# A change to a kernel

A Trainium2 kernel in raw Bass. Each change is traced through the code before it is run; then its result is given, and at the end why.

## The inputs

From the reference program:

~~~python
D_MODEL = 1024
BATCH = 1
SEQ = 512
DEPTH = 2
GRID_W = 64
CTX_LEN = 256
EPS = 1e-6
ROPE_BASE = 10000.0
NEG_INF = -1e30
D_MIX = D_MODEL
GROUP_W = D_MIX // 4
MLA_HEADS = 4
MLA_NOPE = 64
MLA_ROPE = 32
MLA_V = GROUP_W // MLA_HEADS
MLA_Q_RANK = D_MODEL // 4
MLA_KV_RANK = D_MODEL // 8
Q_BLOCK = 128
FN_W = GROUP_W
FN_GROUPS = 4
NA_HEADS = 4
NA_HD = GROUP_W // NA_HEADS
NA_WIN_H = 8
NA_WIN_W = 16
NA_QCOL = 16
NA_KCOL = NA_QCOL + NA_WIN_W
CV_W = GROUP_W
CV_K = 31
D_FF = 4 * D_MODEL
IN_WIDTHS = (MLA_Q_RANK, MLA_KV_RANK, MLA_ROPE, GROUP_W, GROUP_W, GROUP_W, FN_W, 2 * CV_W)
D_IN = MLA_Q_RANK + MLA_KV_RANK + MLA_ROPE + 3 * GROUP_W + FN_W + 2 * CV_W
kernel_name = "hybrid_mla_fnet_natten_conformer_dit"
_drawn_inputs = setup_inputs
def setup_inputs(seed: int = 0) -> dict:
    key = jax.random.key(seed)
    ks = iter(jax.random.split(key, 32))
    def nrm(shape, scale):
        return jax.random.normal(next(ks), shape, jnp.float32) * scale
    def gain(shape):
        return 1.0 + nrm(shape, 0.05)
    L = DEPTH
    return {
        "x": nrm((BATCH, SEQ, D_MODEL), 1.0),
        "c": nrm((BATCH, D_MODEL), 1.0),
        "ctx": nrm((BATCH, CTX_LEN, D_MODEL), 1.0),
        "c_ctx": nrm((D_MODEL,), 1.0),
        "w_mod": nrm((L, D_MODEL, 6 * D_MODEL), 0.5 * D_MODEL ** -0.5),
        "b_mod": nrm((L, 6 * D_MODEL), 0.01),
        "norm1_g": gain((L, D_MODEL)),
        "norm2_g": gain((L, D_MODEL)),
        "w_in": nrm((L, D_MODEL, D_IN), D_MODEL ** -0.5),
        "mla_q_norm": gain((L, MLA_Q_RANK)),
        "mla_w_uq": nrm((L, MLA_Q_RANK, MLA_HEADS * (MLA_NOPE + MLA_ROPE)), MLA_Q_RANK ** -0.5),
        "mla_kv_norm": gain((L, MLA_KV_RANK)),
        "mla_w_ukv": nrm((L, MLA_KV_RANK, MLA_HEADS * (MLA_NOPE + MLA_V)), MLA_KV_RANK ** -0.5),
        "na_rpb": nrm((L, NA_HEADS, 2 * NA_WIN_H - 1, 2 * NA_WIN_W - 1), 0.5),
        "cv_w_dw": nrm((L, CV_K, CV_W), CV_K ** -0.5),
        "cv_b_dw": nrm((L, CV_W), 0.01),
        "cv_ln_g": gain((L, CV_W)),
        "cv_ln_b": nrm((L, CV_W), 0.01),
        "w_out": nrm((L, D_MIX, D_MODEL), D_MIX ** -0.5),
        "w_ff1": nrm((L, D_MODEL, D_FF), D_MODEL ** -0.5),
        "w_ff2": nrm((L, D_FF, D_MODEL), D_FF ** -0.5),
        "final_g": gain((D_MODEL,)),
    }
def setup_inputs(seed=0):
    import zlib
    import numpy as np
    out = dict(_drawn_inputs(seed))
    spreads = {}
    factors = {'ctx': 3.145,
     'b_mod': 2.688,
     'norm1_g': 5.208,
     'mla_q_norm': 8.0,
     'mla_w_uq': 2.798,
     'mla_kv_norm': 8.0,
     'na_rpb': 7.895,
     'cv_b_dw': 8.0,
     'cv_ln_g': 7.353,
     'cv_ln_b': 8.0}
    for name, (base, spread) in spreads.items():
        noise = np.random.default_rng([zlib.crc32(name.encode()), seed]).standard_normal(out[name].shape)
        drawn = base * np.exp(spread * noise) if base else spread * noise
        out[name] = __import__('jax').numpy.asarray(drawn.astype(out[name].dtype))
    for name, factor in factors.items():
        out[name] = (out[name] * factor).astype(out[name].dtype)
    return out
~~~

## The kernel

This version passes the check below. Parts that the changes do not touch are left out, as marked.

~~~python
from contextlib import ExitStack
import concourse.bass as bass
from concourse import mybir
F32 = mybir.dt.float32
F32R = mybir.dt.float32r
ACT = mybir.ActivationFunctionType
ALU = mybir.AluOpType
AX_X = mybir.AxisListType.X
P = 128
D = 1024
KT = D // P
LAT, CTX = 512, 256
T = LAT + CTX
LAYERS = 2
ROWS, COLS = 8, 64
HEADS = 4
HD = 64
FFC = 4
TAPS, HALO = 31, 15
CTX0 = HALO + LAT + HALO
PADW = CTX0 + CTX + 2 * HALO
CONVW = PADW - 2 * HALO
# ... lines 23 to 27 left out
PB, PG1, PG2, PQN, PKVN, PCW, PCB, PLG, PLB = 0, 48, 56, 64, 66, 67, 129, 131, 133
PL = 135
PC = LAYERS * PL
PF = PC + 2 * KT
PE_ = PF + KT
NPAR = PE_ + 1
# ... lines 34 to 39 stand in the diff
    for i in range(16):
        order += [("in", 0, i)] + m0[2 * i:2 * i + 2]
    order += [("out", 0, i) for i in range(8)]
    m1 = [("mod", 1, c, s) for c in range(12) for s in range(4)]
    for j in range(FFC):
        k = 12 * j
# ... lines 46 to 68 left out
def trunk(nc, x, panels, par, w_uq, w_ukv, bias, rope, dft, dft_ch, out):
    ctx = ExitStack()
    with ctx:
        base = (nc.sbuf_base + 31) // 32 * 32
        places = {}
        def at(name, shape, dt, offset):
            places[name] = offset
            return nc.alloc_sbuf_tensor_at(name, shape, dt, offset=base + offset)
        top = [0]
        def new(name, shape, dt=F32, size=None):
            n = 4
            for s in shape[1:]:
                n *= s
            o = top[0]
            top[0] += ((size or n) + 31) // 32 * 32
            return at(name, shape, dt, o)
        ROW = T * 4
        X = new("X", [P, KT, T])
        HHI = new("HHI", [P, KT, T], F32R)
        HLO = new("HLO", [P, KT, T], F32R)
        CHI = new("CHI", [P, KT, T], F32R)
        CLO = new("CLO", [P, KT, T], F32R)
        RAW = new("RAW", [P, RAWS, 1024])
        WLO = at("WLO", [P, RAWS, 1024], F32R, places["RAW"])
        WHI = new("WHI", [P, RAWS, 1024], F32R)
        YPAD = new("YPAD", [P, 2, PADW])
        NAQ = new("NAQ", [P, 2, T])
        NAK = new("NAK", [P, 2, T])
# ... lines 97 to 103 stand in the diff
        PAR = new("PAR", [P, NPAR])
        MODT = new("MODT", [P, LAYERS, 48, 2])
        AC = new("AC", [P, LAYERS, 2, KT, 2])
        CW = new("CW", [P, KT, P], F32R)
        CSILU = new("CSILU", [P, KT, 2])
        MODROW = new("MODROW", [P, 512])
        MT = new("MT", [P, 4, 2])
        NMX = new("NMX", [P, 2, 24])
        SUM = new("SUM", [P, 2, 24])
        RIN = new("RIN", [P, 2, 24])
        assert base + top[0] <= nc.sbuf_usable_end, (base + top[0], nc.sbuf_usable_end)
        h0 = places["HHI"]
        QT = at("QT", [P, HEADS, T], F32, h0)
        KTT = at("KTT", [P, HEADS, T], F32, h0 + 4 * ROW)
        VM = at("VM", [P, 6, 256], F32, h0 + 8 * ROW)
        VN = at("VN", [P, 9, 256], F32, h0 + 10 * ROW)
        PEXP = at("PEXP", [P, 3, T], F32, h0 + 13 * ROW)
        DFT = at("DFT", [P, 2, 1024], F32, h0 + 13 * ROW)
        c0, l0 = places["CHI"], places["CLO"]
        QA = at("QA", [P, 2, T], F32, l0)
        WUQ = at("WUQ", [P, 2, 512], F32, l0 + 2 * ROW)
# ... lines 125 to 131 stand in the diff
        SQQ = at("SQQ", [P, 2, T], F32, c0 + 2 * ROW)
        AB = [at("AB0", [P, 6, 256], F32, c0 + 2 * ROW), at("AB1", [P, 6, 256], F32, l0 + 2 * ROW)]
# ... lines 134 to 140 stand in the diff
        HT = at("HT", [P, 2, T], F32, places["NAK"])
        SQ = at("SQ", [P, 2, T], F32, places["CACC"])
        RELU = at("RELU", [P, 2, T], F32, places["NAQ"])
        SQF = at("SQF", [P, 2, T], F32, places["NAK"])
        PTM = [at("PTM0", [P, 6, LAT], F32, places["NAQ"]), at("PTM1", [P, 6, LAT], F32, places["BM"])]
        CTMP = at("CTMP", [P, T], F32, places["CS"])
        OUTT = at("OUTT", [P, 2, LAT], F32, places["NAK"])
        PS = ctx.enter_context(nc.psum_tensor("PS", [P, 8 * 512], F32))
        G = [PS[:, 0:1024], PS[:, 1024:2048]]
        bank = [PS[:, 512 * b:512 * (b + 1)] for b in range(8)]
        STAT = PS[:, 2048:2048 + T]
        MODACC, MODTP = bank[7], bank[6]
        def sem(name):
# ... lines 154 to 160 stand in the diff
        mod_row, mod_tp, mod_part, mod_done = (
            sem(n) for n in ("mod_row", "mod_tp", "mod_part", "mod_done"))
        ac_ready = sem("ac_ready")
        sq_ready, sq_used, ln_done, rstd_ready, xn_ready, hhi_ready, hlo_ready = (
            sem(n) for n in
            ("sq_ready", "sq_used", "ln_done", "rstd_ready", "xn_ready", "hhi_ready",
             "hlo_ready"))
# ... lines 168 to 177 stand in the diff
        (mean_done, cen_done, csq_done, var_done, cln_done, crstd_done, cn_done) = per_layer(
            "mean_done", "cen_done", "csq_done", "var_done", "cln_done", "crstd_done", "cn_done")
        def per_att(n):
            return [[sem(f"{n}_{a}_l{k}") for a in ("na", "mla")] for k in L2]
        (s_ready, s_bias, nm_ready, exp_done, ri_ready, pn_ready, t_ready, pt_ready, pt_used) = (
            per_att(n) for n in ("s_ready", "s_bias", "nm_ready", "exp_done", "ri_ready", "pn_ready", "t_ready",
                                 "pt_ready", "pt_used"))
        hid_hi, hid_lo = per_layer("hid_hi", "hid_lo")
        out_ready, out_sent = sem("out_ready"), [sem("out_sent0"), sem("out_sent1")]
        def pcol(l, c, n=1):
            return PAR[:, l * PL + c:l * PL + c + n]
# ... lines 189 to 193 left out
        G_IN = [0]
        JOBS = [["kn0", "kn1", "kn2", "kn3", "vm0", "vm1", "q0", "q1", "q2", "q3", "vn0", "vn1", "vn2"]
# ... lines 196 to 200 left out
        G_IN.append(G_FF[0] + 64)
        G_JOB.append(G_IN[1] + 16)
# ... lines 203 to 206 left out
        def units(l, a):
# ... lines 208 to 211 left out
            return [u for h in range(HEADS) for u in
                    [(h, q, False) for q in range(4)] + ([(h, q, True) for q in range(2)] if l == 0 else [])]
        def n_att(l):
            return len(units(l, 0)), len(units(l, 1))
        S_RING, T_RING, P_RING = [3, 2], [2, 1], 3
        def s_at(a, u, n):
            return PS[:, (512, 1024)[a] * (u % S_RING[a]):][:, 0:n]
        def t_at(a, u, n):
# ... lines 220 to 226 stand in the diff
        block = ctx.enter_context(nc.Block())
        @block.sync
        def _(sp):
            def load(i, p, n):
                sp.dma_start(RAW[:, i, :], panels[p, :, :]).then_inc(raw_in[i], 16)
# ... lines 232 to 255 left out
            sp.dma_start(CS[64:P, :], rope).then_inc(rope_in[0], 16)
            sp.dma_start(BM[:], bias[0]).then_inc(bias_in[0], 16)
            stream(RAWS, P_IN[0] + 8 - RAWS)
            for l in L2:
# ... lines 260 to 262 left out
                sp.dma_start(WUQ[:], w_uq[l]).then_inc(wu_in[l], 16)
                sp.dma_start(WUKV[:], w_ukv[l]).then_inc(wu_in[l], 16)
                stream(P_IN[l] + 8, P_FF[l] + 6 - P_IN[l] - 8)
                if l == 0:
                    sp.wait_ge(cat_lo[0], 8)
                    sp.dma_start(BM[:], bias[1]).then_inc(bias_in[1], 16)
                    sp.dma_start(CS[64:P, :], rope).then_inc(rope_in[1], 16)
# ... lines 270 to 276 left out
        def _(act):
# ... lines 278 to 285 left out
            def square(k, kt, w, n):
                act.wait_ge(g_free[n % 2], n // 2 + 1)
# ... lines 288 to 295 left out
            def modulate(k, l, n, w):
                act.wait_ge(ac_ready, 2 * l + n + 1)
                for kt in range(KT):
# ... lines 299 to 301 left out
                    for v, (a, b) in enumerate(spans(w)):
# ... lines 303 to 305 left out
                        last = act.activation(HHI[:, kt, a:b], XN[:, kt % 2, a:b], ACT.Identity, bias=sh, scale=ac)
                    last.then_inc(hhi_ready, 1)
            def cat_tile(l, f, pieces):
                if f:
                    act.wait_ge(cat_lo[l], f)
                c = CAT_ORDER[f]
                for a, b, src, func, kw, perm in pieces:
                    for dst in (CTMP[:, a:b], CHI[:, c, a:b]):
                        if perm:
                            dst = dst.rearrange("p (c r) -> p c r", r=ROWS)
                        last = act.activation(dst, src, func, **kw)
# ... lines 317 to 323 stand in the diff
                    act.wait_ge(nm_ready[l][a], u + 1)
                    if u >= P_RING:
                        act.wait_ge(t_ready[l][a], u - P_RING + 1)
                    act.activation(PEXP[:, u % P_RING, 0:n], s_at(a, u, n), ACT.Exp, bias=NMX[:, a, u:u + 1],
                                   scale=(1.0, MLA_SCALE)[a], accum_out=SUM[:, a, u:u + 1]).then_inc(
                        exp_done[l][a], 1)
                def turned(u):
                    h, q, c = us[u]
                    act.wait_ge(t_ready[l][a], u + 1)
                    if a == 0:
                        n = CTX if c else LAT
                        if u >= P_RING:
                            act.wait_ge(pt_used[l][a], u - P_RING + 1)
                        dst = PTN[:, u % P_RING, 0:n // P, :]
                        src = t_at(a, u, n).rearrange("p (t q) -> p t q", q=P)
                    else:
                        n = CTX if c else T
# ... lines 341 to 346 left out
                def finish(hh):
                    act.wait_ge(pt_used[l][a], (hh + 1) * (len(us) // 2 if a == 0 else 4 if l == 0 else 2))
                    pieces = [(0, LAT, av_at(a, 0), ACT.Copy, {}, False)]
                    if l == 0:
                        pieces.append((LAT, T, av_at(a, 1)[:, 0:CTX], ACT.Copy, {}, False))
                    cat_tile(l, f + hh, pieces)
# ... lines 353 to 359 stand in the diff
                    if 0 <= s - lag < len(us):
# ... lines 361 to 369 stand in the diff
                    for a, b in spans(w):
# ... lines 371 to 387 stand in the diff
                split_hi(p, p)
            act.wait_ge(x_in, 16)
            for c in range(4):
                for s in range(4):
                    p = 4 * c + s
# ... lines 393 to 399 left out
            for l in L2:
# ... lines 401 to 404 left out
                for idx, (kind, i) in enumerate(IN_STEPS[l]):
# ... lines 406 to 411 left out
                    tile, n = TILES[i], G_IN[l] + i
# ... lines 413 to 417 left out
                    free = g_free[n % 2]
                    ct = int(tile[-1]) if tile[-1].isdigit() else 0
                    if tile[0] == "a":
                        act.activation(CACC[:, ct, 0:wt], src, ACT.Copy).then_inc(free, 1)
                    elif tile[0] == "g":
                        if ct:
                            act.wait_ge(glu_done[l], 1)
                        act.activation(SIG[:, 0:wt], src, ACT.Sigmoid).then_inc(free, 1)
                    elif tile == "kv":
# ... lines 427 to 434 left out
                    if tile == "f0":
                        act.wait_ge(kv_stat[l], 1)
                        act.activation(RKV[:], STAT, ACT.Ln, bias=EPSC, scale=1.0 / 128).then_inc(kv_ln[l], 1)
                        act.wait_ge(kv_ln[l], 1)
                        act.activation(RKV[:], RKV[:], ACT.Exp, scale=-0.5).then_inc(kv_rstd[l], 1)
                    if tile == "nq0":
                        act.wait_ge(q_stat[l], 1)
                        rq = SQQ[:, 0, 0:w]
                        act.activation(rq, STAT[:, 0:w], ACT.Ln, bias=EPSC, scale=1.0 / 256).then_inc(q_ln[l], 1)
                        act.wait_ge(q_ln[l], 1)
# ... lines 445 to 448 left out
                for h in range(HEADS):
                    last = act.activation(KTT[64:96, h, :], KRT[64:96, :], ACT.Copy)
                last.then_inc(kt_ready[l], 1)
                for i, job in enumerate(JOBS[l]):
                    n = G_JOB[l] + i
                    if job[:2] == "ab":
                        continue
                    act.wait_ge(job_done, JD[l] + i + 1)
                    j = int(job[-1])
                    free = g_free[n % 2]
                    if job[:2] == "kn":
                        act.activation(KTT[0:64, j, :], G[n % 2][0:64, 0:T], ACT.Copy).then_inc(free, 1)
                    elif job[0] == "q":
                        act.activation(QT[0:64, j, 0:w], G[n % 2][0:64, 0:w], ACT.Copy).then_inc(q_nope[l], 1)
                    else:
# ... lines 464 to 469 stand in the diff
                    act.dma_start(DFT[:, s % 2, :], dft[s]).then_inc(dft_in[l][s % 2], 16)
                for ct in range(2):
                    n = G_DFT[l] + ct
                    act.wait_ge(job_done, JD[l] + len(JOBS[l]) + ct + 1)
# ... lines 474 to 480 stand in the diff
                for m in range(KT):
                    split_hi((P_OUT[l] + m + AHEAD) % RAWS, P_OUT[l] + m + AHEAD)
                    if m:
                        square(k, m - 1, w, G_OUT[l] + m - 1)
                square(k, KT - 1, w, G_OUT[l] + KT - 1)
                rstd(k, w)
                modulate(k, l, 1, w)
                def chunk(l, j, last_chunk):
                    w = T if l == 0 else LAT
                    steps = FF_STEPS[l]
                    for idx, (kind, i) in enumerate(steps):
# ... lines 492 to 501 left out
                        if i < KT:
# ... lines 503 to 505 left out
                            act.activation(RELU[:, i % 2, 0:w], G[n % 2][:, 0:w], ACT.Relu).then_inc(
                                g_free[n % 2], 1)
                            act.wait_ge(g_free[n % 2], j * KT + (n // 2 + 1))
# ... lines 509 to 519 left out
        def _(pe):
            def three(dst, wk, k_slot, hi, lo, kt, w, start, stop):
                wcol = slice(wk * P, (wk + 1) * P)
                for wt, xt, first, last in ((WHI, hi, True, False), (WHI, lo, False, False), (WLO, hi, False, True)):
                    for a, b in spans(w):
                        mm = pe.matmul(dst[:, a:b], wt[:, k_slot, wcol], xt[:, kt, a:b], start=start and first,
                                       stop=stop and last)
# ... lines 527 to 551 left out
            def attention(l, a):
                us = units(l, a)
                per = len(us) // 2
                def scores(u):
# ... lines 556 to 558 left out
                    q0 = (LAT if c else 0) + q * P
                    if a == 0:
                        hp = slice(HD * (h % 2), HD * (h % 2) + HD)
                        lhs = NAQ[hp, h // 2, q0:q0 + P]
                        keys = [(0, LAT, T)] if c else [(0, WINDOW0[q], WINDOW0[q] + 256), (256, LAT, T)]
                        src = [(o, NAK[hp, h // 2, x0:x1]) for o, x0, x1 in keys]
                    else:
                        lhs = QT[0:96, h, q0:q0 + P]
# ... lines 567 to 572 left out
                def turn(u):
                    h, q, c = us[u]
                    n = (CTX if c else (LAT, T)[a]) // P
                    pe.wait_ge(pn_ready[l][a], u + 1)
                    if u >= T_RING[a]:
                        pe.wait_ge(pt_ready[l][a], u - T_RING[a] + 1)
                    tp = t_at(a, u, n * P)
                    for t in range(n):
                        mm = pe.transpose(tp[:, t * P:(t + 1) * P], PEXP[:, u % P_RING, t * P:(t + 1) * P], IDENT[:])
                    mm.then_inc(t_ready[l][a], 1)
                def values(u):
# ... lines 584 to 590 stand in the diff
                        tiles = {0: [0, 1], 1: [6, 7], 2: [7, 8], 3: [2, 3]}[q] + [4, 5]
                    dst = av_at(0, int(c))[HD * (h % 2):HD * (h % 2) + HD, q * P:(q + 1) * P]
                    for t, vt in enumerate(tiles):
                        mm = pe.matmul(dst, VN[:, vt, HD * h:HD * h + HD], PTN[:, u % P_RING, t, :],
                                       start=(t == 0), stop=(t == len(tiles) - 1))
                    mm.then_inc(pt_used[l][0], 1)
                def values_head(u):
# ... lines 598 to 601 left out
                    if h >= 2:
                        pe.wait_ge(cat_hi[l], 7)
                    tiles = [4, 5] if c else range(6)
                    n = CTX if c else LAT
                    src = PTC[:, h % 2, :, :] if c else PTM[h % 2]
                    dst = av_at(1, int(c))[HD * (h % 2):HD * (h % 2) + HD, 0:n]
                    for t, vt in enumerate(tiles):
                        mm = pe.matmul(dst, VM[:, vt, HD * h:HD * h + HD], src[:, t, :], start=(t == 0),
                                       stop=(t == len(tiles) - 1))
                    mm.then_inc(pt_used[l][1], 1)
                la, lb = 2, 3
# ... lines 613 to 628 stand in the diff
                        mm = pe.matmul(STAT[:, a:b], ONES[:], CACC[:, ct, a + s:b + s], start=(ct == 0), stop=(ct == 1))
                mm.then_inc(mean_done[l], 1)
            def conv_variance(l):
                w = T if l == 0 else LAT
                for ct in range(2):
                    pe.wait_ge(csq_done[l], ct + 1)
# ... lines 635 to 641 stand in the diff
                for s in range(4):
                    p = 4 * c + s
                    pe.wait_ge(lo_done, p + 1)
                    if s == 0 and c:
                        pe.wait_ge(mod_row, c)
                    mm = mod_panel(p % RAWS, s)
# ... lines 648 to 651 left out
            for l in L2:
                w = T if l == 0 else LAT
                k = 2 * l
                for idx, (kind, i) in enumerate(IN_STEPS[l]):
# ... lines 656 to 664 left out
                    n = G_IN[l] + i
                    if n >= 2:
                        pe.wait_ge(g_free[n % 2], n // 2)
                    wt = width(l, TILES[i])
# ... lines 669 to 675 left out
                    if TILES[i] == "q1":
                        pe.wait_ge(*in_sq(l, "kv"))
                        for a, b in spans(T):
                            mm = pe.matmul(STAT[:, a:b], ONES[:], RKV[:, a:b], start=True, stop=True)
                        mm.then_inc(kv_stat[l], 1)
                    if TILES[i] == "f1":
                        pe.wait_ge(*in_sq(l, "q1"))
                        pe.wait_ge(kv_ln[l], 1)
                        for ct in range(2):
                            for a, b in spans(w):
                                mm = pe.matmul(STAT[:, a:b], ONES[:], SQQ[:, ct, a:b], start=(ct == 0), stop=(ct == 1))
# ... lines 687 to 692 stand in the diff
                    n = G_JOB[l] + i
                    j = int(job[-1])
                    pe.wait_ge(g_free[n % 2], n // 2)
                    dst = G[n % 2]
                    if job[:2] == "kn":
                        for a, b in spans(T):
                            mm = pe.matmul(dst[0:64, a:b], WUKV[:, 64 * j:64 * j + 64], KVA[:, a:b], start=True, stop=True)
                    elif job[:2] == "vm":
# ... lines 701 to 703 left out
                    elif job[0] == "q":
# ... lines 705 to 710 left out
                    elif job[:2] == "vn":
# ... lines 712 to 716 left out
                                                  IDENT[:])
                    else:
                        if j == 0:
                            pe.wait_ge(const_in, 16)
                        for ct in range(2):
# ... lines 722 to 727 stand in the diff
                for s in range(4):
                    pe.wait_ge(dft_in[l][s % 2], 16 * (s // 2 + 1))
                    for ct in range(2):
                        for cs in range(2):
                            mm = pe.matmul(G[(n + ct) % 2][:, 0:LAT], AB[ct][:, s, cs * P:(cs + 1) * P],
                                           DFT[:, s % 2, cs * 512:(cs + 1) * 512], start=(s == 0 and cs == 0),
                                           stop=(s == 3 and cs == 1))
                        if l == 1 and s == 3:
                            mm.then_inc(job_done, 1)
                    if l == 0 or s < 3:
                        mm.then_inc(dft_used[l], 1)
                if l == 0:
                    pe.wait_ge(dft_in[l][0], 48)
                    for ct in range(2):
                        for s in range(2):
                            for cs in range(2):
                                mm = pe.matmul(G[(n + ct) % 2][:, LAT:T], AB[ct][:, 4 + s, cs * P:(cs + 1) * P],
# ... lines 745 to 753 stand in the diff
                    p, n = P_OUT[l] + m, G_OUT[l] + m
                    pe.wait_ge(lo_done, p + 1)
                    pe.wait_ge(g_free[n % 2], n // 2)
                    for f, kt in enumerate(CAT_ORDER):
                        if m == 0:
# ... lines 759 to 765 left out
                def chunk(l, j, last_chunk):
                    w = T if l == 0 else LAT
                    steps = FF_STEPS[l]
                    for idx, (kind, i) in enumerate(steps):
# ... lines 770 to 779 left out
                        pe.wait_ge(g_free[n % 2], j * 8 + n // 2)
# ... lines 781 to 801 left out
        def _(dve):
# ... lines 803 to 806 left out
            def mod_finish(l, c, cc):
# ... lines 808 to 810 left out
                for v in range(2):
                    last = dve.tensor_tensor(MT[:, :, v], tp[:, :, v], b, ALU.add)
                last.then_inc(mod_part, 1)
                dve.wait_ge(mod_part, c + 1)
                for v in range(2):
                    last = dve.tensor_tensor(MODT[:, l, bass.ds(4 * cc, 4), v], tp[:, :, 2 + v], MT[:, :, v], ALU.add)
                last.then_inc(mod_done, 1)
            def coef(l, n):
                for v in range(2):
                    last = dve.scalar_tensor_tensor(AC[:, l, n, :, v], MODT[:, l, (SC1, SC2)[n]:(SC1, SC2)[n] + KT, v], 1.0,
                                                    pcol(l, (PG1, PG2)[n], KT), ALU.add, ALU.mult)
                last.then_inc(ac_ready, 1)
            def normalize(k, w):
                dve.wait_ge(rstd_ready, k + 1)
                for kt in range(KT + 1):
                    if kt < KT:
                        if kt >= 2:
                            dve.wait_ge(hhi_ready, KT * k + kt - 1)
                        dve.tensor_tensor(XN[:, kt % 2, 0:w], X[:, kt, 0:w], RSTD[:, 0:w], ALU.mult).then_inc(
# ... lines 830 to 835 left out
            def cat_low(l, f):
                w = T if l == 0 else LAT
                c = CAT_ORDER[f]
                dve.wait_ge(cat_hi[l], f + 1)
                dve.tensor_tensor(CLO[:, c, 0:w], CTMP[:, 0:w], CHI[:, c, 0:w].bitcast(F32), ALU.subtract).then_inc(
                    cat_lo[l], 1)
            def residual(l, m, n, gate, w):
                for v, (a, b) in enumerate(spans(w)):
                    last = dve.scalar_tensor_tensor(X[:, m, a:b], G[n % 2][:, a:b], MODT[:, l, gate + m, v:v + 1],
                                                    X[:, m, a:b], ALU.mult, ALU.add)
                last.then_inc(g_free[n % 2], 1)
            def attention(l, a):
                us = units(l, a)
                per = len(us) // 2
                def maxima(u):
                    h, q, c = us[u]
                    n = CTX if c else (LAT, T)[a]
                    dve.wait_ge(s_ready[l][a], u + 1)
                    S = s_at(a, u, n)
                    if a == 0 and not c:
                        dve.tensor_tensor(S[:, 0:256], S[:, 0:256], BM[:, VARIANT[q], h, :], ALU.add).then_inc(
# ... lines 857 to 860 left out
                    else:
                        dve.tensor_reduce(RIN[:, a, u:u + 1], S, AX_X, ALU.max, negate=True).then_inc(s_bias[l][1], 1)
                        dve.wait_ge(s_bias[l][1], u + 1)
                        dve.tensor_scalar(NMX[:, a, u:u + 1], RIN[:, a, u:u + 1], MLA_SCALE, None, ALU.mult).then_inc(
                            nm_ready[l][a], 1)
                def norm(u):
                    h, q, c = us[u]
                    n = CTX if c else (LAT, T)[a]
# ... lines 869 to 872 left out
                    dve.tensor_scalar(pr, pr, RIN[:, a, u:u + 1], None, ALU.mult).then_inc(pn_ready[l][a], 1)
                if a == 0:
                    dve.wait_ge(bias_in[l], 16)
                for s in range(len(us) + 5):
                    if s < len(us):
                        maxima(s)
# ... lines 879 to 887 stand in the diff
                for ct in range(2):
                    for a, b in spans(w):
                        s = 0 if a == 0 else CTX0 - LAT
                        y = CACC[:, ct, a + s:b + s]
                        last = dve.scalar_tensor_tensor(y, STAT[:, a:b], -1.0 / 256, y, ALU.mult, ALU.add)
                    last.then_inc(cen_done[l], 1)
            def conv_low(l):
                w = T if l == 0 else LAT
                dve.wait_ge(crstd_done[l], 1)
                for ct in range(2):
                    for a, b in spans(w):
                        s = 0 if a == 0 else CTX0 - LAT
                        y = CACC[:, ct, a + s:b + s]
                        last = dve.tensor_tensor(y, y, RSTDC[:, a:b], ALU.mult)
# ... lines 902 to 908 stand in the diff
            dve.wait_ge(cw_ready, 2)
            dve.wait_ge(c_ready, 1)
            dve.tensor_copy(CW[:, :, 0:2], CSILU[:]).then_inc(c_ready, 1)
            dve.wait_ge(c_ready, 2)
            dve.tensor_tensor(CW[:, :, 2:4], CSILU[:], CW[:, :, 0:2].bitcast(F32), ALU.subtract).then_inc(cw_ready, 1)
# ... lines 914 to 922 left out
            for l in L2:
# ... lines 924 to 928 left out
                    coef(1, 1)
                normalize(k, T)
                for idx, (kind, i) in enumerate(IN_STEPS[l]):
                    p = P_IN[l] + idx
                    split_lo((p + AHEAD) % RAWS, p + AHEAD)
# ... lines 934 to 939 stand in the diff
                        dve.tensor_tensor(KRT[64:96, :], G[n % 2][64:96, 0:T], CS[64:96, :], ALU.mult)
                        dve.tensor_tensor(ROT[64:96, :], G[n % 2][96:128, 0:T], CS[96:128, :], ALU.mult).then_inc(
                            g_free[n % 2], 1)
                        dve.wait_ge(g_free[n % 2], n // 2 + 1)
                        dve.tensor_tensor(KRT[64:96, :], KRT[64:96, :], ROT[64:96, :], ALU.add).then_inc(kr_ready[l], 1)
                    if l == 0 and i and i % 2 == 0:
                        mod_finish(0, 4 + i // 2 - 1, 4 + i // 2 - 1)
                    if tile == "f0":
                        dve.wait_ge(kv_rstd[l], 1)
                        dve.scalar_tensor_tensor(KVA[:], KVA[:], pcol(l, PKVN), RKV[:], ALU.mult, ALU.mult).then_inc(
                            kvn_ready[l], 1)
                    if tile == "nq0":
                        dve.wait_ge(q_rstd[l], 1)
                        for ct in range(2):
                            last = dve.scalar_tensor_tensor(QA[:, ct, 0:w], QA[:, ct, 0:w], pcol(l, PQN + ct),
                                                            SQQ[:, 0, 0:w], ALU.mult, ALU.mult)
                        last.then_inc(qn_ready[l], 1)
                if l == 0:
# ... lines 958 to 963 stand in the diff
                    if job[0] == "q":
                        dve.wait_ge(q_nope[l], j + 1)
                        if j:
                            dve.wait_ge(q_part[l], 2 * j)
                        dve.tensor_tensor(QT[64:96, j, 0:w], G[n % 2][64:96, 0:w], CS[64:96, 0:w], ALU.mult)
                        dve.tensor_tensor(ROT[64:96, 0:w], G[n % 2][96:128, 0:w], CS[96:128, 0:w], ALU.mult).then_inc(
                            g_free[n % 2], 1)
# ... lines 971 to 984 stand in the diff
                    p, n = P_OUT[l] + m, G_OUT[l] + m
                    split_lo((p + AHEAD) % RAWS, p + AHEAD)
                    dve.wait_ge(w_used, p + 1)
                    residual(l, m, n, GT1, w)
                normalize(k, w)
# ... lines 990 to 1012 left out
            for kt in range(KT):
                if kt >= 2:
                    dve.wait_ge(out_sent[kt % 2], 16 * (kt // 2))
                dve.scalar_tensor_tensor(OUTT[:, kt % 2, :], X[:, kt, 0:LAT], PAR[:, PF + kt:PF + kt + 1], RSTD[:, 0:LAT],
                                         ALU.mult, ALU.mult).then_inc(out_ready, 1)
        @block.gpsimd
        def _(pool):
            pool.memset(IDENT[:], 0.0).then_inc(consts, 1)
            pool.wait_ge(consts, 1)
# ... lines 1022 to 1062 stand in the diff
    from concourse.bass_utils import run_bass_kernel_spmd
    a = {k: np.asarray(v) for k, v in inputs.items()}
    def panel(w):
        kk, m = w.shape
        return w.reshape(kk // P, P, m // P, P).transpose(2, 1, 0, 3).reshape(m // P, P, kk)
    order = np.arange(LAT).reshape(ROWS, COLS).T.reshape(-1)
# ... lines 1069 to 1086 left out
    for p, (name, l, *at) in enumerate(panel_order()):
        part = packed[name, l]
        for i in at:
# ... lines 1090 to 1098 left out
    par += [np.stack([columns(a["c"][0]), columns(a["c_ctx"])], 2).reshape(P, 2 * KT), columns(a["final_g"]),
            np.full((P, 1), EPS, np.float32)]
    par = np.concatenate(par, 1)
    uq = a["mla_w_uq"].reshape(LAYERS, 2, P, HEADS, 96)
    uq = np.concatenate([uq, uq[..., 64 + swap]], -1).transpose(0, 2, 1, 3, 4).reshape(LAYERS, P, 2, 512)
    ukv = a["mla_w_ukv"].reshape(LAYERS, P, HEADS, 2, HD).transpose(0, 1, 3, 2, 4).reshape(LAYERS, P, 512)
    bias = np.empty((LAYERS, P, 3, HEADS, 256), np.float32)
    qc, qr = np.repeat(np.arange(16), ROWS), np.tile(np.arange(ROWS), 16)
    kc, kr = np.repeat(np.arange(32), ROWS), np.tile(np.arange(ROWS), 32)
    for v, block in enumerate((0, 1, 3)):
        col, key = 16 * block + qc[:, None], WINDOW0[block] // ROWS + kc[None, :]
# ... lines 1110 to 1130 left out
    n = np.arange(CTX)
    w = (2 * np.pi * (np.outer(n, n) % CTX) / CTX).reshape(2, P, CTX).transpose(1, 0, 2).reshape(1, P, 512)
# ... lines 1133 to 1143 left out
    back = np.arange(LAT).reshape(COLS, ROWS).T.reshape(-1)
    return y[back].reshape(1, LAT, D)
~~~

## The check

Each version is built for the chip and then run in the instruction-level simulator with its race detector on. The run must end, and the outputs must be finite and agree with the reference within bounds. A version can fail by a data race, a semaphore race, a deadlock, NaN or inf, wrong values, a read of memory that it has not written, or a refusal by the build. The simulator fills memory that was never written with NaN and refuses most reads of bytes that still belong to an earlier tile.

## Change 1, to the kernel above

~~~diff
--- before.py
+++ after.py
@@ -34,6 +34,10 @@
 SH1, SC1, GT1, SH2, SC2, GT2 = (KT * i for i in range(6))
 TILES = ["a0", "g0", "a1", "g1", "kv", "kr", "q0", "q1", "f0", "f1", "nq0", "nq1", "nk0", "nk1", "nv0", "nv1"]
 KEYS = {"kv", "kr", "nk0", "nk1", "nv0", "nv1"}
+CONV_STEP = 5
+CONV_ORDER = [(0, k) for k in range(2 * CONV_STEP)]
+for _k in range(TAPS):
+    CONV_ORDER += [(1, _k)] + ([(0, _k + 2 * CONV_STEP)] if _k + 2 * CONV_STEP < TAPS else [])
 def panel_order():
     order = [("mod", 0, c, s) for c in range(4) for s in range(4)]
     m0 = [("mod", 0, c, s) for c in range(4, 12) for s in range(4)]
@@ -97,7 +101,6 @@
         CACC = new("CACC", [P, 2, CONVW])
         BM = new("BM", [P, 3, HEADS, 256])
         CS = new("CS", [P, T])
-        CTAP = new("CTAP", [P, CONVW])
         CSD = new("CSD", [P, 256])
         IDENT = new("IDENT", [P, P])
         ONES = new("ONES", [P, P])
@@ -125,7 +128,7 @@
         WUKV = at("WUKV", [P, 512], F32, l0 + 2 * ROW + 4096)
         NAVT = at("NAVT", [P, 2, T], F32, l0 + 4 * ROW)
         SIG = at("SIG", [P, T], F32, l0 + 6 * ROW)
-        PTN = at("PTN", [P, 3, 4, P], F32, l0 + 6 * ROW)
+        PTN = at("PTN", [P, 3, 4, P], F32, places["YPAD"])
         RSTDC = at("RSTDC", [P, T], F32, l0 + 6 * ROW)
         KVA = at("KVA", [P, T], F32, c0)
         RKV = at("RKV", [P, T], F32, c0 + ROW)
@@ -134,7 +137,7 @@
         FU = at("FU", [P, 2, T], F32, c0 + 4 * ROW)
         KRT = at("KRT", [P, T], F32, c0 + 6 * ROW)
         ROT = at("ROT", [P, T], F32, c0 + 7 * ROW)
-        SQC = at("SQC", [P, 2, T], F32, c0 + 6 * ROW)
+        SQC = at("SQC", [P, 2, T], F32, l0 + 6 * ROW)
         RSTD = at("RSTD", [P, T], F32, places["YPAD"])
         PTC = at("PTC", [P, 2, 2, CTX], F32, places["YPAD"])
         XN = at("XN", [P, 2, T], F32, places["NAQ"])
@@ -154,7 +157,7 @@
             return ctx.enter_context(nc.semaphore(name))
         raw_in = [sem(f"raw_in{i}") for i in range(RAWS)]
         hi_done, lo_done, w_used = sem("hi_done"), sem("lo_done"), sem("w_used")
-        job_done = sem("job_done")
+        job_done, pads_ready = sem("job_done"), sem("pads_ready")
         g_free = [sem("g_free0"), sem("g_free1")]
         par_in, x_in, const_in, c_ready, cw_ready, consts = (
             sem(n) for n in ("par_in", "x_in", "const_in", "c_ready", "cw_ready", "consts"))
@@ -168,10 +171,10 @@
         L2 = range(LAYERS)
         def per_layer(*names):
             return ([sem(f"{n}_l{k}") for k in L2] for n in names)
-        (bias_in, rope_in, wu_in, in_evac, glu_in, glu_done, conv_step, conv_done, kv_stat, kv_ln, kv_rstd, q_stat, q_ln,
+        (bias_in, rope_in, wu_in, in_evac, glu_done, conv_step, kv_stat, kv_ln, kv_rstd, q_stat, q_ln,
          q_rstd, kvn_ready, qn_ready, kr_part, kr_ready, q_nope, q_part, kt_ready,
          dft_used, cat_hi, cat_lo) = per_layer(
-            "bias_in", "rope_in", "wu_in", "in_evac", "glu_in", "glu_done", "conv_step", "conv_done", "kv_stat", "kv_ln",
+            "bias_in", "rope_in", "wu_in", "in_evac", "glu_done", "conv_step", "kv_stat", "kv_ln",
             "kv_rstd", "q_stat", "q_ln", "q_rstd", "kvn_ready", "qn_ready", "kr_part", "kr_ready", "q_nope",
             "q_part", "kt_ready", "dft_used", "cat_hi", "cat_lo")
         dft_in = [[sem(f"dft_in{s}_l{k}") for s in range(2)] for k in L2]
@@ -220,7 +223,7 @@
             return bank[3 + u % 2][:, 0:n] if a == 0 else PS[:, 2048:2048 + n]
         def av_at(a, c):
             return bank[(5, 6)[a] + c]
-        CAT_ORDER = [4, 5, 2, 3, 6, 7, 0, 1]
+        CAT_ORDER = [6, 7, 4, 5, 2, 3, 0, 1]
         def in_sq(l, tile):
             n = G_IN[l] + TILES.index(tile)
             return g_free[n % 2], n // 2 + 1
@@ -317,7 +320,7 @@
                 last.then_inc(cat_hi[l], 1)
             def attention(l, a):
                 us = units(l, a)
-                f = (2, 6)[a]
+                f = (4, 6)[a]
                 def probs(u):
                     h, q, c = us[u]
                     n = CTX if c else (LAT, T)[a]
@@ -353,7 +356,7 @@
                 lag = 2
                 per = len(us) // 2
                 if a == 0:
-                    act.wait_ge(glu_done[l], 2)
+                    act.wait_ge(conv_step[l], 2 * TAPS)
                 for s in range(len(us) + 5):
                     if s < len(us):
                         probs(s)
@@ -361,9 +364,7 @@
                         turned(s - lag)
                     if s - 4 in (per - 1, 2 * per - 1):
                         finish((s - 4) // per)
-                    if a == 1 and s == 0:
-                        conv_var(l)
-            def conv_var(l):
+            def conv_squares(l):
                 w = T if l == 0 else LAT
                 for ct in range(2):
                     act.wait_ge(cen_done[l], ct + 1)
@@ -371,17 +372,21 @@
                         s = 0 if a == 0 else CTX0 - LAT
                         last = act.activation(SQC[:, ct, a:b], CACC[:, ct, a + s:b + s], ACT.Square)
                     last.then_inc(csq_done[l], 1)
+            def conv_rstd(l):
+                w = T if l == 0 else LAT
                 act.wait_ge(var_done[l], 1)
                 act.activation(RSTDC[:, 0:w], STAT[:, 0:w], ACT.Ln, bias=EPSC, scale=1.0 / 256).then_inc(cln_done[l], 1)
                 act.wait_ge(cln_done[l], 1)
                 act.activation(RSTDC[:, 0:w], RSTDC[:, 0:w], ACT.Exp, scale=-0.5).then_inc(crstd_done[l], 1)
+            def conv_tiles(l):
+                act.wait_ge(q_part[l], 2 * HEADS)
                 for ct in range(2):
                     act.wait_ge(cn_done[l], ct + 1)
                     kw = dict(bias=pcol(l, PLB + ct), scale=pcol(l, PLG + ct))
                     pieces = [(0, LAT, CACC[:, ct, 0:LAT].rearrange("p (r c) -> p c r", r=ROWS), ACT.Silu, kw, True)]
                     if l == 0:
                         pieces.append((LAT, T, CACC[:, ct, CTX0:CTX0 + CTX], ACT.Silu, kw, False))
-                    cat_tile(l, 4 + ct, pieces)
+                    cat_tile(l, ct, pieces)
             act.wait_ge(par_in, 16)
             act.activation(CSILU[:].rearrange("p a b -> p (a b)"), PAR[:, PC:PC + 2 * KT], ACT.Silu).then_inc(c_ready, 1)
             for p in range(AHEAD):
@@ -464,6 +469,11 @@
                         V = VM if job[:2] == "vm" else VN
                         act.activation(V[:, 3 * j:3 * j + 3, :].rearrange("p t d -> p (t d)"), G[n % 2][:, 0:T],
                                        ACT.Copy).then_inc(free, 1)
+                    if job == "kn3":
+                        conv_squares(l)
+                    if job == "q0":
+                        conv_rstd(l)
+                conv_tiles(l)
                 slices = 5 if l == 0 else 4
                 for s in range(2, slices):
                     act.wait_ge(dft_used[l], s - 1)
@@ -474,7 +484,7 @@
                     pieces = [(0, LAT, G[n % 2][:, 0:LAT], ACT.Copy, dict(scale=(LAT * HD) ** -0.5), False)]
                     if l == 0:
                         pieces.append((LAT, T, G[n % 2][:, LAT:T], ACT.Copy, dict(scale=(CTX * HD) ** -0.5), False))
-                    cat_tile(l, ct, pieces)
+                    cat_tile(l, 2 + ct, pieces)
                 attention(l, 0)
                 attention(l, 1)
                 k = 2 * l + 1
@@ -584,7 +594,7 @@
                     h, q, c = us[u]
                     pe.wait_ge(pt_ready[l][0], u + 1)
                     if u >= per:
-                        pe.wait_ge(cat_hi[l], 3)
+                        pe.wait_ge(cat_hi[l], 5)
                     if c:
                         tiles = [4, 5]
                     else:
@@ -613,16 +623,13 @@
                 for s in range(len(us) + lb):
                     if s < len(us):
                         scores(s)
-                    if a == 1 and s == 1:
-                        conv_variance(l)
                     if 0 <= s - la < len(us):
                         turn(s - la)
                     if 0 <= s - lb < len(us):
                         (values, values_head)[a](s - lb)
             def conv_mean(l):
                 w = T if l == 0 else LAT
-                pe.wait_ge(conv_done[l], 2)
-                pe.wait_ge(cat_hi[l], 4)
+                pe.wait_ge(conv_step[l], 2 * TAPS)
                 for ct in range(2):
                     for a, b in spans(w):
                         s = 0 if a == 0 else CTX0 - LAT
@@ -635,7 +642,6 @@
                     for a, b in spans(w):
                         mm = pe.matmul(STAT[:, a:b], ONES[:], SQC[:, ct, a:b], start=(ct == 0), stop=(ct == 1))
                 mm.then_inc(var_done[l], 1)
-                pe.wait_ge(crstd_done[l], 1)
             pe.wait_ge(consts, 2)
             pe.wait_ge(cw_ready, 3)
             for c in range(4):
@@ -687,6 +693,7 @@
                         mm.then_inc(q_stat[l], 1)
                 if l == 0:
                     mod_turn(11)
+                conv_mean(l)
                 pe.wait_ge(wu_in[l], 32)
                 pe.wait_ge(kvn_ready[l], 1)
                 for i, job in enumerate(JOBS[l]):
@@ -722,6 +729,8 @@
                             mm = pe.matmul(dst[:, 256 * ct:256 * ct + 256], FU[:, ct, P * j:P * j + P], CSD[:], start=True,
                                            stop=True)
                     mm.then_inc(job_done, 1)
+                    if job == "vm1":
+                        conv_variance(l)
                 n = G_DFT[l]
                 pe.wait_ge(g_free[n % 2], n // 2)
                 pe.wait_ge(g_free[(n + 1) % 2], (n + 1) // 2)
@@ -745,9 +754,9 @@
                                                DFT[:, 0, cs * 512 + s * 256:cs * 512 + (s + 1) * 256],
                                                start=(s == 0 and cs == 0), stop=(s == 1 and cs == 1))
                         mm.then_inc(job_done, 1)
-                pe.wait_ge(cat_hi[l], 2)
+                pe.wait_ge(crstd_done[l], 1)
+                pe.wait_ge(cat_hi[l], 4)
                 attention(l, 0)
-                conv_mean(l)
                 attention(l, 1)
                 k = 2 * l + 1
                 for m in range(KT):
@@ -879,9 +888,31 @@
                     if 1 <= s <= len(us):
                         norm(s - 1)
                     if s - 4 in (per - 1, 2 * per - 1):
-                        cat_low(l, (2, 6)[a] + (s - 4) // per)
-                    if a == 1 and s == 0:
-                        conv_low(l)
+                        cat_low(l, (4, 6)[a] + (s - 4) // per)
+            def glu(l, ct):
+                if ct == 0:
+                    dve.wait_ge(pads_ready, l + 1)
+                dve.wait_ge(*in_sq(l, f"a{ct}"))
+                dve.wait_ge(*in_sq(l, f"g{ct}"))
+                y = YPAD[:, ct, HALO:HALO + LAT].rearrange("p (r c) -> p c r", r=ROWS)
+                last = dve.tensor_tensor(y, CACC[:, ct, 0:LAT].rearrange("p (c r) -> p c r", r=ROWS),
+                                         SIG[:, 0:LAT].rearrange("p (c r) -> p c r", r=ROWS), ALU.mult)
+                if l == 0:
+                    last = dve.tensor_tensor(YPAD[:, ct, CTX0 + HALO:CTX0 + HALO + CTX], CACC[:, ct, LAT:T],
+                                             SIG[:, LAT:T], ALU.mult)
+                last.then_inc(glu_done[l], 1)
+            def conv_tap(l, at):
+                ct, tap = CONV_ORDER[at]
+                wide = CONVW if l == 0 else LAT
+                acc, y = CACC[:, ct, 0:wide], YPAD[:, ct, tap:tap + wide]
+                if tap == 0:
+                    dve.wait_ge(glu_done[l], ct + 1)
+                    dve.tensor_scalar(acc, y, pcol(l, PCW + ct), pcol(l, PCB + ct), ALU.mult, ALU.add).then_inc(
+                        conv_step[l], 1)
+                else:
+                    dve.wait_ge(conv_step[l], CONV_ORDER.index((ct, tap - 1)) + 1)
+                    dve.scalar_tensor_tensor(acc, y, pcol(l, PCW + 2 * tap + ct), acc, ALU.mult, ALU.add).then_inc(
+                        conv_step[l], 1)
             def conv_center(l):
                 w = T if l == 0 else LAT
                 dve.wait_ge(mean_done[l], 1)
@@ -902,7 +933,7 @@
                     last.then_inc(cn_done[l], 1)
                 dve.wait_ge(cn_done[l], 2)
                 for ct in range(2):
-                    cat_low(l, 4 + ct)
+                    cat_low(l, ct)
             dve.memset(CW[:].bitcast(F32), 0.0).then_inc(cw_ready, 1)
             dve.memset(ONES[:], 1.0)
             dve.memset(MODROW[:], 0.0).then_inc(cw_ready, 1)
@@ -934,6 +965,11 @@
                     if kind == "m":
                         continue
                     tile, n = TILES[i], G_IN[l] + i
+                    if tile in ("a1", "kv"):
+                        glu(l, 0 if tile == "a1" else 1)
+                    if i >= 2:
+                        for c in range(CONV_STEP * (i - 2), min(CONV_STEP * (i - 1), 2 * TAPS)):
+                            conv_tap(l, c)
                     if tile == "kr":
                         dve.wait_ge(rope_in[l], 16)
                         dve.wait_ge(w_used, p + 1)
@@ -958,6 +994,7 @@
                     mod_finish(0, 11, 11)
                     dve.wait_ge(mod_done, 12)
                     coef(0, 1)
+                conv_center(l)
                 for i, job in enumerate(JOBS[l]):
                     n = G_JOB[l] + i
                     j = int(job[-1])
@@ -971,14 +1008,15 @@
                         dve.wait_ge(g_free[n % 2], n // 2 + 1)
                         dve.tensor_tensor(QT[64:96, j, 0:w], QT[64:96, j, 0:w], ROT[64:96, 0:w], ALU.add).then_inc(
                             q_part[l], 2)
+                        if j == HEADS - 1:
+                            conv_low(l)
                     elif job[:2] == "ab":
                         dve.wait_ge(job_done, JD[l] + i + 1)
                         dve.tensor_copy(AB[0][:, j, :], G[n % 2][:, 0:256])
                         dve.tensor_copy(AB[1][:, j, :], G[n % 2][:, 256:512]).then_inc(g_free[n % 2], 1)
                 for ct in range(2):
-                    cat_low(l, ct)
+                    cat_low(l, 2 + ct)
                 attention(l, 0)
-                conv_center(l)
                 attention(l, 1)
                 k = 2 * l + 1
                 for m in range(KT):
@@ -1022,41 +1060,8 @@
             pool.affine_select(out=IDENT[:], in_=IDENT[:], compare_op=ALU.not_equal, fill=1.0, base=0,
                                pattern=[[-1, P]], channel_multiplier=1).then_inc(consts, 1)
             for l in L2:
-                full = l == 0
-                wide = CONVW if full else LAT
                 pool.wait_ge(hlo_ready, KT * (2 * l) + KT)
-                step = 1
-                pool.memset(YPAD[:], 0.0).then_inc(conv_step[l], 1)
-                pool.wait_ge(conv_step[l], 1)
-                for ct in range(2):
-                    n = G_IN[l] + TILES.index(f"g{ct}")
-                    pool.wait_ge(g_free[(n - 1) % 2], (n - 1) // 2 + 1)
-                    pool.wait_ge(g_free[n % 2], n // 2 + 1)
-                    y = YPAD[:, ct, HALO:HALO + LAT].rearrange("p (r c) -> p c r", r=ROWS)
-                    last = pool.tensor_tensor(y, CACC[:, ct, 0:LAT].rearrange("p (c r) -> p c r", r=ROWS),
-                                              SIG[:, 0:LAT].rearrange("p (c r) -> p c r", r=ROWS), ALU.mult)
-                    if full:
-                        last = pool.tensor_tensor(YPAD[:, ct, CTX0 + HALO:CTX0 + HALO + CTX], CACC[:, ct, LAT:T],
-                                                  SIG[:, LAT:T], ALU.mult)
-                    last.then_inc(glu_done[l], 1)
-                for ct in range(2):
-                    pool.wait_ge(glu_done[l], ct + 1)
-                    if ct:
-                        pool.wait_ge(conv_done[l], ct)
-                    pool.tensor_scalar(CACC[:, ct, 0:wide], YPAD[:, ct, 0:wide], pcol(l, PCW + ct), pcol(l, PCB + ct),
-                                       ALU.mult, ALU.add)
-                    for tap in range(1, TAPS):
-                        pool.tensor_scalar(CTAP[:, 0:wide], YPAD[:, ct, tap:tap + wide], pcol(l, PCW + 2 * tap + ct), None,
-                                           ALU.mult).then_inc(conv_step[l], 1)
-                        step += 1
-                        pool.wait_ge(conv_step[l], step)
-                        last = pool.tensor_tensor(CACC[:, ct, 0:wide], CACC[:, ct, 0:wide], CTAP[:, 0:wide], ALU.add)
-                        if tap == TAPS - 1:
-                            last.then_inc(conv_done[l], 1)
-                        else:
-                            last.then_inc(conv_step[l], 1)
-                            step += 1
-                            pool.wait_ge(conv_step[l], step)
+                pool.memset(YPAD[:], 0.0).then_inc(pads_ready, 1)
 def kernel(**inputs):
     import numpy as np
     import concourse.bacc as bacc
~~~

### Trace

1. The hunks in order.
- `CONV_ORDER`: 62 (ct, tap) pairs.
- `CTAP` removed.
- `PTN` moves to `YPAD`'s bytes; `SQC` moves to `l0 + 6*ROW`, two rows, over `SIG` and `RSTDC` in row 6.
- Semaphores: `pads_ready` added; `glu_in`, `conv_done` removed.
- `CAT_ORDER` = [6,7,4,5,2,3,0,1]; positions: conv 0-1, DFT 2-3, NA 4-5, MLA 6-7.
- ACT: NA attention waits `conv_step >= 62`; `conv_var` split into `conv_squares` (after kn3), `conv_rstd` (after q0), `conv_tiles` (after the jobs).
- PE: `cat_hi` 3→5; `conv_mean` before the jobs, `conv_variance` after vm1; `crstd_done` and `cat_hi 4` before attention.
- DVE: new `glu`, `conv_tap`; `conv_center` before the jobs; `conv_low` after q3.
- Pool: in the per-layer loop only the `YPAD` memset remains.

2. `CONV_ORDER`: (0,0..9), then (1,0),(0,10),(1,1),(0,11)…(1,20),(0,30),(1,21..30): 10+31+21 = 62. At i=2 slots 0-4, i=3 slots 5-9, i=4 slots 10-14, after `glu(l,1)` at "kv"; i=14 gives 60-61, i=15 the empty range(65,62). Each tap waits for its predecessor's index+1, all increments from DVE. Slot 10 is (1,0) and waits `glu_done >= 2`, issued just before. The weight column `PCW + 2*tap + ct` tops out at 67+61 = 128 < PCB 129.

3. GLU. `glu(0)` waits a0 and g0; ACT's g1 write of `SIG` waits `glu_done 1`. Can DVE reach i=2 before ACT blocks? DVE's steps up to i=2 need only split work of panels ahead, which ACT issues before tile g1. Tap 0 overwrites `CACC[:,ct]` after `glu_done ct+1`. At l=1, ACT's a0 write to `CACC` follows the norm chain. All operands are SBUF at partition 0; `scalar_tensor_tensor` with a pointer scalar on DVE has the same form as the `KVA` line. In-place `acc` is an exact overlap. `YPAD` pads come from the memset, gated by `pads_ready >= l+1`.

4. `STAT` reuse. `conv_mean` writes `STAT`; the previous reader is ACT's `Ln` at "nq0" (q_ln). PE waits only `conv_step 62`. DVE at i=10 waits `q_rstd` before issuing slots 45-61, so count 62 comes after q_ln. Closed. DVE `conv_center` reads `STAT` after `mean_done`. `conv_variance` rewrites it after `csq_done 1`, which follows only `cen_done 1`. Could PE overwrite `STAT` while centre ct=1 still reads it? The variance ct=0 matmuls wait `csq_done >= 1`; that needs `cen_done >= 1` only. However PE runs `conv_variance` after vm1, and vm1 (job 5) waits `g_free` for kn3's copy, vm... job 5 needs job 3's copy (kn3), issued before `conv_squares`. So that wait does not cover `cen_done 2`. The q jobs come later. The chain is PE write of `STAT` ← csq 1 ← cen 1, with centre ct=1 reading `STAT` unordered by these printed waits.

5. Testing step 4 against the passing order. There `conv_variance` ran at MLA s=1, after `scores(0)` and `scores(1)`; DVE's `conv_center` ran before `attention(l,1)`. Line 633-634 has the same loop `pe.wait_ge(csq_done[l], ct + 1)`. What ordered centre ct=1 there? The waits of `scores` (lines 556-558) are left out; score 1 of a 2-ring needs no maximum, so `csq_done 1` was probably also the last DVE-derived wait. In the new order the earlier PE waits are `mean_done`-free: `wu_in`, `kvn_ready` (both before `conv_center`), `g_free` up to kn3's copy. Job vm0 (i=4) waits kn2's copy, vm1 waits kn3's; both precede the squares in ACT order. Lines 701-703 are left out. Real timing: centre ct=1 is two DVE operations of 512 and 256 columns straight after ct=0, while ACT needs to square ct=0 (two activations, about the same length) before PE starts. Formally unordered, yet the structure is inherited with no visible new gap; it stays an open risk.

6. `SQC` against `RSTDC` and `SIG`. `SQC[:,0]` is row 6 of `CLO`. `SIG`'s last read is `glu(1)`, before `cen_done`. `RSTDC` is written after `var_done`, the last variance matmul; the Trainium skill, TensorE page, states matmuls complete in program order, so both `SQC` reads are done. `conv_low` reads `RSTDC` under its own name after `crstd_done`.

7. Conv cat tiles: c = 6, 7. `CHI[:,6]` lies on `KRT`, `CHI[:,7]` on `ROT`. `KRT` is read by ACT's own KTT copies, ending in `kt_ready`; `ROT` by DVE's q adds, covered by `q_part >= 8`. Are the KTT copies complete? PE's q jobs or DVE's chain need not wait `kt_ready`, but ACT's later increments (kn copies, `q_nope`) come back through `q_part`, and ScalarE's queue is strict FIFO (Trainium skill, PSUM page). `CLO[:,6]` overwrites `RSTDC` after `cn_done 2`; `CLO[:,7]` overwrites `SQC[:,1]`, read before `var_done`. `CTMP` lies on `CS`: the last `CS` readers are the q rope products, before `q_part 8`. `CTMP` reuse is gated by `cat_lo >= f`.

8. Deadlock in the job phase. ACT: kn0-3, squares (needs `cen_done`, from DVE directly after the input steps), vm0, vm1, q0, `conv_rstd` (needs `var_done`, PE after vm1 needs `csq_done 2`, available). q1-3, vn0-2, then `conv_tiles`. DVE after q3 enters `conv_low`, blocking in `cat_low(0)` until ACT's `cat_hi 1`. ACT skips the "ab" jobs and needs only `job_done` for vn2 (i=12); vn0 needs q2's `g_free`, vn1 q3's (before `conv_low`), vn2 vn0's copy. No "ab" job is needed provided they follow vn2, as the printed list begins that way. ACT then completes both tiles, DVE resumes with ab0. No cycle.

9. DFT aliasing. `AB0` sits on `SQQ`, `AB1` on `WUQ`/`WUKV`; unchanged. DFT tiles at positions 2,3 write c = 4, 5: `CHI` rows 4-5 on `FU`, `CLO` on `NAVT`, as before. ACT's `cat_tile(2)` waits `cat_lo 2`. PE waits `cat_hi 4` before NA scores overwrite banks 0-2. NA's transposes use banks 3-4; bank 4 is `STAT`, last read by ACT's `Ln`, covered by `crstd_done`. `av_at(0,·)` bank 5 likewise.

10. NA tiles write c = 2, 3 on `SQQ`/`AB0`, and `CLO` on `AB1`: after DFT, covered. `values` second half waits `cat_hi 5` = first NA finish; MLA `cat_hi 7` still matches position 6. MLA's `t_at` at 2048 previously followed `conv_mean`'s `cat_hi 4` wait (NA finish 1, reading banks 5-6). That wait is gone. MLA turn writes banks 4-5 (768 columns): bank 5 is NA's `av_at(0,0)`, read by ACT's `finish(1)`. `turn(0)` waits `pn_ready[1] >= 1`, which needs `exp_done` of MLA probs(0), issued on ACT after NA's finish; FIFO closes it. MLA scores write banks 0-3; bank 3 is read by NA's `turned`, whose `pt_ready` PE awaited in `values`.

11. `PTN` on `YPAD`: 3·4·128·4 = 6144 bytes against `YPAD`'s 2·828·4 = 6624; fits. ACT waits `conv_step 62` before writing. `PTC` on the same bytes is written in MLA's `turned(4)`, after `t_ready` of MLA, which follows NA's last `values` matmuls on PE. `RSTD` follows later. `PTM0` on `NAQ..` extends 12288 bytes over NAQ and NAK only; `PTM1` on `BM`. Output projection reads `CAT_ORDER` positions consistently; c values map to the same groups as before.

12. Weighing. No certain fault was found. Semaphore count falls by one, SBUF shrinks. The riskiest access is the variance write of `STAT` against centre ct=1 (steps 4-5), gated only by `csq_done` on the printed lines; a race report there is possible. Other new accesses close on `q_part >= 8`, `conv_step >= 62`, `crstd_done`. The forecast is a pass, with a data race as the alternative.

Verdict before the run: it passes the check (chance of passing: 57 in 100).

### Result

The version failed with a data race.

~~~text
PsumBankConflict: PSUM bank conflict (core 0): PE WRITE(PS) and the earlier DVE READ(PS) both use PSUM bank 4, partitions 0-31, and nothing orders them: the earlier instruction is DVE instruction #215 and engine PE is only synchronized with DVE instructions through #214.
Prior Instruction I-9045 : DVE TensorScalarPtr out=[dt.float32@CACC_60_set+798:[[1596, 128], [1, 512]]] in=[dt.float32@PS_set+2048:[[4096, 128], [1, 512]], -0.00390625, dt.float32@CACC_60_set+798:[[1596, 128], [1, 512]]] op0=AluOpType.mult reverse0=False op1=AluOpType.add reverse1=False apply_transpose=False is_tensor_scalar_addr=False is_scalar_tensor_tensor=True is_tensor_tensor_scan=False negate_second_output=False 
Current Instruction I-3325 :  PE Matmult wait:S[csq_done_l0]>=1 out=[dt.float32@PS_set+2048:[[4096, 128], [1, 512]]] in=[dt.float32@SQC_97_set:[[1536, 128], [1, 512]], dt.float32@ONES_65_set:[[128, 128], [1, 128]]] start_tensor_calc=True stop_tensor_calc=False tile_size=(128, 128) tile_position=(0, 0) 
~~~

## Trying a fix

Step 4 found this: DVE instruction #215, `conv_center`'s ct=1 read of `STAT` in bank 4, is unordered with the PE write admitted by `csq_done_l0` >= 1, which covers DVE only through #214. The first variance matmul must wait for both squares, hence both centred tiles.

~~~diff
--- before.py
+++ after.py
@@ -639,5 +639,5 @@
                 w = T if l == 0 else LAT
                 for ct in range(2):
-                    pe.wait_ge(csq_done[l], ct + 1)
+                    pe.wait_ge(csq_done[l], 2)
                     for a, b in spans(w):
                         mm = pe.matmul(STAT[:, a:b], ONES[:], SQC[:, ct, a:b], start=(ct == 0), stop=(ct == 1))
~~~

ACT raises `csq_done` to 2 only after `cen_done` 2, which follows the last DVE read of `STAT`, so both banks are released before the first variance matmul. No cycle appears: the squares follow kn3 on ACT, while PE waits after vm1, and `conv_center` needs only `mean_done`. Semaphore totals and SBUF stay the same. A later fault in the moved attention or conv tiles could still show, but their printed chains close; a pass is likely. Chance of passing: 87 in 100.

The patched version passed the check.

The run confirms that waiting for `csq_done` 2 closes the race; the patched version was not run on a chip. The patch orders more than needed. "must wait for both squares" is false: besides the ct=0 squares, which it reads, only both centred tiles have to precede the first variance matmul. Given up is the overlap of the ct=0 variance matmuls with the ct=1 squares. A `pe.wait_ge(cen_done[l], 2)` ahead of the loop, with the old `csq_done` waits kept, would order the reported pair.

## Why change 1 failed

The passing kernel has the same loop, but there ACT called `conv_var` at `a == 1 and s == 0`, after `probs(0)` had waited on `nm_ready[l][1]`, which DVE raises after both tiles were centred. Moving the squares behind "kn3" left that wait behind.

The rule comes from the Trainium skill, PSUM page: two engines on one bank × quadrant at once raise `PSUM_COLLISION` and colliding readers mostly get wrong data. A chip would be harmed whenever the two overlap, and an early write would replace the mean sums (not run).

The trace in hindsight. Step 4 found the exact pair: "centre ct=1 reading `STAT` unordered by these printed waits". Step 5 lowered it to an open risk with "Formally unordered, yet the structure is inherited with no visible new gap". That assumed, unchecked, that the old position had the same gap. It did not: step 5 looked to the omitted `scores` lines and missed the printed cover on ACT, so the gap was new. Step 5 also weighed "Real timing", but the check fails any unordered pair of two engines on one bank × quadrant, whatever the durations.

The printed waits sufficed for a forecast of failure. Lines 701-703, which PE runs before `conv_variance`, are left out, and the message shows that they add no cover. ACT issues `conv_squares` after the kn3 copy, so the `g_free` waits of vm0 and vm1 carry nothing from `cen_done`. Step 12 should have ranked this as a fault.

Step 12's "Semaphore count falls by one" is false: two per-layer names go (four semaphores) and one arrives, a net fall of three.

To carry over. When an instruction that rewrites a shared region is moved, or the producer of a count that it waits for is moved, follow the waits ahead of its first write back to their producers and confirm that together they cover every earlier access that conflicts with the write, reads and writes alike; in PSUM, take the region by bank × quadrant. A pair found unordered on the printed waits is a race forecast, even if timing looks safe or the loop is inherited.
